# A change to a kernel

A Trainium2 kernel in raw Bass. Each change is traced through the code before it is run; then its result is given, and at the end why.

## The inputs

From the reference program:

~~~python
D_MODEL = 2048
BATCH = 1
SEQ = 256
DEPTH = 1
CHUNK = 64
EPS = 1e-6
ATTN_WIDTH = D_MODEL // 2
HEAD_DIM = 64
N_Q_HEADS = ATTN_WIDTH // HEAD_DIM
N_KV_HEADS = max(1, N_Q_HEADS // 8)
Q_PER_KV = N_Q_HEADS // N_KV_HEADS
WINDOW = 128
WINDOW_CHUNKS = max(1, WINDOW // CHUNK)
KEY_BLOCK = WINDOW_CHUNKS * CHUNK
RET_WIDTH = D_MODEL - ATTN_WIDTH
RET_HEAD_DIM = 256
N_RET_HEADS = RET_WIDTH // RET_HEAD_DIM
D_FF = 4 * D_MODEL
KV_WIDTH = N_KV_HEADS * HEAD_DIM
IN_COLS = ATTN_WIDTH + 2 * KV_WIDTH + 4 * RET_WIDTH
N_MOD = 6
kernel_name = "hybrid_swa_sink_retention_block"
_drawn_inputs = setup_inputs
def setup_inputs(seed: int = 0) -> dict:
    key = jax.random.key(seed)
    ks = jax.random.split(key, 16)
    f32 = jnp.float32
    nrm = lambda k, shape, s: jax.random.normal(k, shape, f32) * s
    return {
        "x": nrm(ks[0], (BATCH, SEQ, D_MODEL), 1.0),
        "c": nrm(ks[1], (BATCH, D_MODEL), 1.0),
        "w_ada": nrm(ks[2], (DEPTH, D_MODEL, N_MOD * D_MODEL), 0.5 * D_MODEL ** -0.5),
        "b_ada": nrm(ks[3], (DEPTH, N_MOD * D_MODEL), 0.01),
        "g_mix": 1.0 + nrm(ks[4], (DEPTH, D_MODEL), 0.02),
        "w_in": nrm(ks[5], (DEPTH, D_MODEL, IN_COLS), D_MODEL ** -0.5),
        "beta_attn": 1.0 + nrm(ks[6], (DEPTH, ATTN_WIDTH), 0.02),
        "sinks": nrm(ks[7], (DEPTH, N_Q_HEADS), 1.0),
        "g_ret": 1.0 + nrm(ks[8], (DEPTH, RET_WIDTH), 0.02),
        "w_out": nrm(ks[9], (DEPTH, D_MODEL, D_MODEL), D_MODEL ** -0.5),
        "g_ffn": 1.0 + nrm(ks[10], (DEPTH, D_MODEL), 0.02),
        "w1": nrm(ks[11], (DEPTH, D_MODEL, D_FF), D_MODEL ** -0.5),
        "w2": nrm(ks[12], (DEPTH, D_FF, D_MODEL), D_FF ** -0.5),
        "g_final": 1.0 + nrm(ks[13], (D_MODEL,), 0.02),
    }
def setup_inputs(seed=0):
    import zlib
    import numpy as np
    out = dict(_drawn_inputs(seed))
    spreads = {}
    factors = {'b_ada': 2.878,
     'g_mix': 5.408,
     'beta_attn': 25.723,
     'sinks': 8.0,
     'g_ret': 38.336,
     'g_ffn': 18.901,
     'g_final': 7.88}
    for name, (base, spread) in spreads.items():
        noise = np.random.default_rng([zlib.crc32(name.encode()), seed]).standard_normal(out[name].shape)
        drawn = base * np.exp(spread * noise) if base else spread * noise
        out[name] = __import__('jax').numpy.asarray(drawn.astype(out[name].dtype))
    for name, factor in factors.items():
        out[name] = (out[name] * factor).astype(out[name].dtype)
    return out
~~~

## The kernel

This version passes the check below. Parts that the changes do not touch are left out, as marked.

~~~python
from contextlib import ExitStack
import numpy as np
import concourse.bass as bass
from concourse import mybir
F32 = mybir.dt.float32
F32R = mybir.dt.float32r
ACT = mybir.ActivationFunctionType
ALU = mybir.AluOpType
AX_X = mybir.AxisListType.X
P = 128
D = 2048
T = 256
TT = T // P
KT = D // P
# ... lines 15 to 17 left out
ATTN = D // 2
RET_HEAD = 256
RET_HEADS = (D - ATTN) // RET_HEAD
PAIRS = ATTN // P
FF = 4 * D
# ... lines 23 to 28 left out
STRIPS = D // TOK_COLS
# ... lines 30 to 32 left out
KR0 = QR0 + D - ATTN
VR0 = KR0 + D - ATTN
GR0 = VR0 + D - ATTN
# ... lines 36 to 45 left out
J_B = len(w_in_jobs(0, []))
J_BQ, J_BGR = J_B + 1, J_B + 8
J_OA = J_BGR + 3
J_V = next(j for j, job in enumerate(JOBS) if job[1:] == (VR0 + TOK_COLS, 0, KT))
J_OR = J_OA + STRIPS
J_MLP = J_OR + STRIPS
OPEN = 4
N_GROUPS = [2] + [nk // (8 if kind == "feat" else 4) for kind, _, _, nk in JOBS[1:]]
GROUPS = [(j, q) for q in range(2) for j in range(OPEN)] + [(j, q) for j in range(OPEN, len(JOBS)) for q in range(N_GROUPS[j])]
FIRST = [GROUPS.index((j, 0)) for j in range(len(JOBS))]
LAST_GROUP = [GROUPS.index((j, N_GROUPS[j] - 1)) for j in range(len(JOBS))]
G_B, G_OA = FIRST[J_B], FIRST[J_OA]
SUPER = FF // D
G_MLP = len(GROUPS)
F_JOBS = D // FEAT_COLS
T_GROUPS = 4
SH1, SC1, GT1, SH2, SC2, GT2 = (n * D for n in range(6))
MOD_UNITS = [(GT1, 1), (SC2, 0), (GT2, 1)]
ACC_OF = (None, 0, 1, 1, 0)
PRE = 5 * KT
BIASES = (None, 32, 32, 48, 48)
CHUNKS = [(0, 2), (2, 2), (4, 2), (6, 2), (8, 2), (10, 2), (12, 4)]
SEGMENTS = [(0, 4), (4, 4), (8, 8)]
CHUNKS_BEFORE = [0, 2, 4, 7]
def values_group(b):
    return FIRST[J_BQ] + 7 + 2 * b
def tiles_before(g):
    second = min(KT, (0, 0, 4, 6)[g] if g < OPEN else KT)
    return KT + second + min(KT, max(0, 16 * (g - OPEN) // 15)) + min(2 * KT, max(0, (g - G_B + 1) * 8 // 9))
ITEMS = [("tile", n) for n in range(KT)]
for _g in range(G_MLP):
    while sum(i[0] == "tile" for i in ITEMS) < tiles_before(_g):
        ITEMS.append(("tile", sum(i[0] == "tile" for i in ITEMS)))
    if _g - 2 in [values_group(b) for b in range(PAIRS)]:
        ITEMS += [("row", _g - 2 - values_group(0)), ("row", _g - 1 - values_group(0))]
    ITEMS.append(("group", _g))
ITEM_OF_GROUP = [i for i, item in enumerate(ITEMS) if item[0] == "group"]
ITEM_OF_TILE = [i for i, item in enumerate(ITEMS) if item[0] == "tile"]
ITEM_OF_ROW = [i for i, item in enumerate(ITEMS) if item[0] == "row"]
READY = [max(0, i + 1 - KT) for i in range(len(ITEMS))]
FILLS = [sum(i % SLOTS == slot for i in range(len(ITEMS))) for slot in range(SLOTS)]
V_MIX, V_FFN, V_BETA, V_GRET, V_C = 0, 16, 32, 40, 48
def key_count(t):
    return P * (t + 1)
def build(nc, x, c, w_ada, b_ada, g_mix, w_in, beta_attn, sinks, g_ret, w_out, g_ffn, w1, w2,
          g_final, consts, decay_in, out):
    with ExitStack() as ctx:
        base = 16512
        place = {"at": base}
        def region(kib):
            at = place["at"]
            place["at"] += int(kib * 1024)
            return at
        def sb(name, shape, dt, offset):
            return nc.alloc_sbuf_tensor_at(name, shape, dt, offset=offset)
        def sem(name):
            return ctx.enter_context(nc.semaphore(name))
        x_sb = sb("x_sb", [P, TT, D], F32, region(16))
        act_hl = sb("act_hl", [P, KT, 2 * T], F32R, region(32))
        early_sums = sb("early_sums", [P, TOK_COLS], F32, place["at"] - 8192)
        y_at = region(32)
        xn_T = sb("xn_T", [P, KT, T], F32, y_at)
        xn2 = sb("xn2", [P, TT, D], F32, y_at + 16384)
        gate = sb("gate", [P, TT, D - ATTN], F32, y_at)
        qk_ret = sb("qk_ret", [P, 2 * PAIRS, T], F32, y_at + 16384)
        y_part = sb("y_part", [P, TT, D], F32, y_at + 16384)
        rows = sb("rows", [P, TOK_COLS], F32, y_at + 8192)
        h2_T = sb("h2_T", [P, KT, T], F32, y_at)
        hid_hl = sb("hid_hl", [P, KT, 2 * T], F32R, y_at)
        stage_at = region(48)
        stage = sb("stage", [P, SLOTS, G], F32, stage_at)
        gate_rows = sb("gate_rows", [P, 2, D], F32, stage_at + STAGES * G * 4)
        w_hi = sb("w_hi", [P, 2, G], F32R, region(16))
        w_lo = sb("w_lo", [P, 2, G], F32R, region(16))
        acc = sb("acc", [P, 2, D], F32, region(16))
        r_at = region(16)
        q_T = sb("q_T", [P, PAIRS, T], F32, r_at)
        v_ret = sb("v_ret", [P, 2, TT, TOK_COLS], F32, r_at + 8192)
        f_acc = sb("f_acc", [P, TT, D], F32, r_at)
        k_dup = sb("k_dup", [P, 2, T], F32, region(2))
        v_att = sb("v_att", [P, TT, KV_COLS], F32, region(1))
        p_at = region(6)
        tmp_at = region(3)
        probs = [sb("probs_even", [P, 768], F32, p_at), sb("probs_odd", [P, 768], F32, tmp_at)]
        probs_T = sb("probs_T", [P, 768], F32, p_at + 3072)
        diag = sb("diag", [P, TT, P], F32, p_at)
        decay = sb("decay", [P, RET_HEADS, 384], F32, p_at)
        tmp = sb("tmp", [P, 2, T], F32, tmp_at)
        vec_rows = sb("vec_rows", [64, P], F32, tmp_at)
        cst = sb("cst", [P, P + 384], F32, region(2))
        ident, dist = cst[:, 0:P], cst[:, P:P + 384]
        ones = sb("ones", [P, P], F32, region(0.5))
        small = sb("small", [P, 348], F32, region(348 / 256))
# ... lines 139 to 145 left out
        rstd = small[:, 216:218]
# ... lines 147 to 161 left out
        ps = ctx.enter_context(nc.psum_tensor("ps", [P, 4, 512], F32))
        vec_loaded, x_loaded, cst_loaded, sinks_loaded = map(sem, ("vec_loaded", "x_loaded", "cst_loaded", "sinks_loaded"))
        decay_loaded, gfin_loaded, out_stored = map(sem, ("decay_loaded", "gfin_loaded", "out_stored"))
        bias_loaded = [sem(f"bias_loaded{n}") for n in range(2)]
        stage_full = [sem(f"stage_full{n}") for n in range(SLOTS)]
        gate_rows_full = [sem(f"gate_rows_full{n}") for n in range(2)]
        hi_ready = sem("hi_ready")
        lo_ready = sem("lo_ready")
        group_used = sem("group_used")
        evacuated = sem("evacuated")
        cross_copied = sem("cross_copied")
        acc_zeroed, gate_rows_used, ones_set, inv_ready = map(
            sem, ("acc_zeroed", "gate_rows_used", "ones_set", "inv_ready"))
        vec_turned, vec_ready, mod_summed, mod_ready = map(sem, ("vec_turned", "vec_ready", "mod_summed", "mod_ready"))
        squares, normed, turned, turned_out = map(sem, ("squares", "normed", "turned", "turned_out"))
        h_ready, mod_hi, act_ready = map(sem, ("h_ready", "mod_hi", "act_ready"))
        kv_spread, kv_ready, scaled_keys = map(sem, ("kv_spread", "kv_ready", "scaled_keys"))
        scores_done, logits_ready, exp_done, probs_ready = map(sem, ("scores_done", "logits_ready", "exp_done", "probs_ready"))
        probs_turned, probs_T_ready, pv_done, att_hi, att_ready = map(
            sem, ("probs_turned", "probs_T_ready", "pv_done", "att_hi", "att_ready"))
        qk_done, qk_decayed, gate_silu, ret_done, ret_normed = map(
            sem, ("qk_done", "qk_decayed", "gate_silu", "ret_done", "ret_normed"))
        ret_turned, ret_hi, ret_ready = map(sem, ("ret_turned", "ret_hi", "ret_ready"))
        gate_spread, gate_copied, x_updated, hid_f32, hid_hi, hid_ready, act_out = map(
            sem, ("gate_spread", "gate_copied", "x_updated", "hid_f32", "hid_hi", "hid_ready", "act_out"))
        vec_step = sem("vec_step")
        out_ready = sem("out_ready")
        f_zeroed = sem("f_zeroed")
        var_ready, std_ready = map(sem, ("var_ready", "std_ready"))
        x_normed = sem("x_normed")
        rows_loaded, rows_summed = map(sem, ("rows_loaded", "rows_summed"))
        first_rows_done = sem("first_rows_done")
        tile_summed, tile_added, early_loaded, early_added, quarters_summed, quarters_copied = map(
            sem, ("tile_summed", "tile_added", "early_loaded", "early_added", "quarters_summed", "quarters_copied"))
        gained = sem("gained")
        w_ada_v = w_ada[0].rearrange("(k p) n -> p k n", p=P)
        w_in_v = w_in[0].rearrange("(k p) n -> p k n", p=P)
        w_out_v = w_out[0].rearrange("(k p) n -> p k n", p=P)
        w1_v = w1[0].rearrange("(k p) n -> p k n", p=P)
        w2_v = w2[0].rearrange("(k p) n -> p k n", p=P)
        x_v = x[0].rearrange("(t p) n -> p t n", p=P)
        out_v = out[0].rearrange("(t p) n -> p t n", p=P)
        def group_source(j, q):
            kind, c0, k0, nk = JOBS[j]
            if kind == "feat":
                n = nk // N_GROUPS[j]
                return w_in_v[:, k0 + n * q:k0 + n * (q + 1), c0:c0 + FEAT_COLS]
            w = w_in_v if kind in ("tok", "wide") else w_out_v
            return w[:, k0 + 4 * q:k0 + 4 * q + 4, c0:c0 + TOK_COLS]
        def group_width(g):
            j = GROUPS[g][0]
            return JOBS[j][3] // N_GROUPS[j] * (FEAT_COLS if JOBS[j][0] == "feat" else TOK_COLS)
        def tile_width(n):
            return 2 * SEGMENTS[n // KT][1] * P if n < 3 * KT else D
        def bank_view(b):
            return ps_job[:, b, :] if b < 4 else ps[:, b - 4, :]
        def banks(j):
            if j in (1, 2):
                return [0, 1] if j == 1 else [4, 5]
            if j in (0, OPEN - 1):
# ... lines 222 to 250 left out
        def _(sp):
# ... lines 252 to 257 left out
            for i, (what, n) in enumerate(ITEMS):
# ... lines 259 to 261 left out
                elif what == "tile" or what == "row":
                    k, c0 = n % KT, MOD_UNITS[n // KT - 3][0] if what == "tile" else SH2
                    src = w_ada[0, k * P:(k + 1) * P, c0:c0 + D].rearrange("p (a n) -> p a n", a=1)
# ... lines 265 to 277 left out
            def w1_block(s, g0, m0=0):
                with sp.Fori(m0, F_JOBS // 2) as m:
                    w1_groups(s * D + m * (2 * FEAT_COLS), g0 + m * 4)
            def w2_block(s, g0, with_ada):
                def job(n, n_static):
                    if with_ada:
                        sp.wait_ge(gate_rows_used, s * 4 + (3 + n_static))
                        rows = w_ada_v[:, bass.ds(s * 4 + (4 + n_static), 1), GT2:GT2 + D].rearrange("p a n -> p (a n)")
# ... lines 286 to 296 left out
            def load_gate_rows(m):
# ... lines 298 to 301 left out
                sp.dma_start(gate_rows[:, m % 2, :], w_ada[0, m * P:(m + 1) * P, GT2:GT2 + D]).then_inc(gate_rows_full[m % 2], 16)
# ... lines 303 to 313 left out
            half = slice(0, D // 2)
            sp.wait_ge(out_ready, 1)
            sp.dma_start(out_v[:, 0, half], f_acc[:, 0, half]).then_inc(out_stored, 16)
            for t in range(TT):
# ... lines 318 to 320 left out
                sp.dma_start(out_v[:, t, D // 2:D], f_acc[:, t, D // 2:D]).then_inc(out_stored, 16)
            sp.wait_ge(out_stored, 16 * 2 * TT)
        @block.gpsimd
        def _(pool):
# ... lines 325 to 358 left out
            pool.dma_start(acc[:, 0, :], g_final.rearrange("(a n) -> a n", a=1).to_broadcast([P, D])).then_inc(gfin_loaded, 16)
# ... lines 360 to 363 left out
        def _(act):
# ... lines 365 to 370 left out
            act.dma_start(x_sb[:, :, :], x_v).then_inc(x_loaded, 16)
            act.dma_start(sink_row, sinks.to_broadcast([P, 16])).then_inc(sinks_loaded, 16)
            act.wait_ge(x_loaded, 16)
            for t in range(TT):
                nc.scalar.activation(act_hl[:, 4 * t:4 * t + 4, :], x_sb[:, t, :].rearrange("p (k n) -> p k n", k=4), ACT.Square,
# ... lines 376 to 421 left out
            def row_squares(n, junk):
                for t in range(TT):
                    act.wait_ge(x_updated, squared[0] - TT + 1)
                    act.wait_ge(squares, squared[0])
                    nc.scalar.activation(junk, x_sb[:, t, n * 512:(n + 1) * 512], ACT.Square,
# ... lines 427 to 442 left out
            def exps(b):
                act.wait_ge(logits_ready, b + 1)
                for t in range(TT):
                    nk, at = key_count(t), 256 * t
                    for e in range(2):
                        s = slice(at + e * nk, at + (e + 1) * nk)
# ... lines 449 to 451 left out
            def normalise(b):
                act.wait_ge(inv_ready, b + 1)
                for t in range(TT):
                    nk, at = key_count(t), 256 * t
                    for e in range(2):
                        s = slice(at + e * nk, at + (e + 1) * nk)
# ... lines 458 to 478 left out
            for g, (j, q) in enumerate(GROUPS):
# ... lines 480 to 491 left out
                if g == OPEN:
# ... lines 493 to 505 left out
                if g in (LAST_GROUP[J_BGR] + 3, LAST_GROUP[J_BGR + 1] + 3):
                    n = (g - LAST_GROUP[J_BGR] - 3) // 2
                    act.wait_ge(evacuated, J_BGR + n + 1)
                    cols = slice(n * TOK_COLS, (n + 1) * TOK_COLS)
# ... lines 510 to 562 left out
            def w2_block(g0, fill0, n_last, last):
                for jj in range(STRIPS):
                    for q in range(T_GROUPS):
                        u = 4 * jj + q
                        round_group(g0 + u, u % STAGES, u % 2, fill0(q) + jj)
                        if jj == 0 and q == 0:
                            hidden_cross(n_last, g0, (PB + 1) % 2)
                        if jj == 0 and q == 1:
                            hidden_head(n_last, KT - 2)
                        if last and jj > 0 and q == 1:
                            row_squares(jj - 1, act_hl[:, 0, :])
                        if last and q == 2:
                            if jj == 0:
                                act.wait_ge(hid_ready, n_last + 1)
                            copy_gate(jj, STRIPS + jj + 1)
            with act.Fori(0, SUPER - 1) as s:
                g0 = G_MLP + 16 + s * 32
                w2_block(g0, lambda q: fills(G_MLP + 16, q) + s * 8, 7 + s * 8, False)
                g1 = G_MLP + 32 + s * 32
                fill1 = lambda u: fills(G_MLP + 32, u) + s * 8
                n1 = 8 + s * 8
                w1_first(n1, g1, fill1, True)
                w1_rest(n1, g1, fill1)
            gl = G_MLP + 16 + 32 * (SUPER - 1)
            w2_block(gl, lambda q: fills(gl, q), 8 * SUPER - 1, True)
            row_squares(STRIPS - 1, act_hl[:, 0, :])
            root(std, mean_sq, 4)
            act.wait_ge(normed, 2)
            act.wait_ge(gained, STRIPS - 1)
            nc.scalar.activation(f_acc[:, 1, 0:D // 2], f_acc[:, 1, 0:D // 2], ACT.Copy, scale=rstd[:, 1:2]).then_inc(act_out, 1)
            act.wait_ge(act_out, 1)
            act.dma_start(out_v[:, 1, 0:D // 2], f_acc[:, 1, 0:D // 2]).then_inc(out_stored, 16)
            third = slice(2 * TOK_COLS, 3 * TOK_COLS)
            nc.scalar.activation(f_acc[:, 1, third], f_acc[:, 1, third], ACT.Copy, scale=rstd[:, 1:2]).then_inc(act_out, 1)
        @block.tensor
        def _(pe):
            pe.wait_ge(vec_loaded, 80)
            pe.wait_ge(cst_loaded, 16)
            nc.tensor.transpose(ps[:, 0, 0:64], vec_rows[:, :], ident[0:64, 0:64]).then_inc(vec_turned, 1)
            def turn_normed(rounds):
                for r in rounds:
                    if r == 0:
                        pe.wait_ge(vec_ready, 1)
                    if r >= 4:
                        pe.wait_ge(turned_out, r - 3)
                    for e in range(2):
                        for t in range(TT):
                            k = 2 * r + e
                            last = nc.tensor.matmul(ps[:, r % 4, e * T + t * P:e * T + (t + 1) * P], x_sb[:, t, k * P:(k + 1) * P],
                                                    diag[:, t, :], start=True, stop=True)
                    last.then_inc(turned, 1)
            def sum_early(k):
                item = ITEM_OF_TILE[k]
                pe.wait_ge(stage_full[item % SLOTS], 16 * (item // SLOTS + 1))
                for n in range(4):
                    last = nc.tensor.matmul(ps_job[32 * n:32 * n + 32, 3, 0:2 * P], vec_T[:, V_C + k:V_C + k + 1].to_broadcast([P, 32]),
                                            stage[:, item % SLOTS, n * 2 * P:(n + 1) * 2 * P], start=(k == 0), stop=False)
                last.then_inc(tile_summed, 1)
            def sum_early_added():
                pe.wait_ge(tile_added, KT // 2)
                for n in range(4):
                    last = nc.tensor.matmul(ps_job[32 * n:32 * n + 32, 3, 0:2 * P], ones[:, 0:32], acc[:, 0, (4 + n) * 2 * P:(5 + n) * 2 * P],
                                            start=False, stop=True)
                last.then_inc(tile_summed, 1)
            pe.wait_ge(vec_ready, 1)
            for k in range(0, 12, 2):
                sum_early(k)
            pe.wait_ge(normed, 1)
            turn_normed(range(4))
            for k in range(12, KT, 2):
                sum_early(k)
            pe.wait_ge(ones_set, 1)
            sum_early_added()
            def turn_second(r):
                pe.wait_ge(x_normed, r // 2 + 1)
                if r >= 4:
                    pe.wait_ge(h_ready, KT + 2 * (r - 4) + 2)
                for e in range(2):
                    for t in range(TT):
                        k = 2 * r + e
                        last = nc.tensor.transpose(ps[:, r % 4, e * T + t * P:e * T + (t + 1) * P], xn2[:, t, k * P:(k + 1) * P], ident)
                last.then_inc(turned, 1)
            def sum_mod(a, bank, col):
                for k in range(KT):
                    last = nc.tensor.matmul(ps[:, bank, col + k:col + k + 1], acc[:, a, k * P:(k + 1) * P], ones[:, 0:1], start=True, stop=True)
                last.then_inc(mod_summed, 1)
            def sum_quarters(dst, a, cols):
                for n in range(4):
                    last = nc.tensor.matmul(dst[32 * n:32 * n + 32, 0:cols], ones[:, 0:32], acc[:, a, n * cols:(n + 1) * cols],
                                            start=True, stop=True)
                last.then_inc(quarters_summed, 1)
            def turn_quarters(dst, chunks):
                for m in range(chunks):
                    o = dst[:, 0:4 * chunks].rearrange("p (n m) -> p n m", m=chunks)[:, :, m]
                    last = nc.tensor.matmul(o, early_sums[:, m * P:(m + 1) * P], ident.rearrange("p (n c) -> p n c", c=32)[:, :, 0], start=True, stop=True)
                last.then_inc(mod_summed, 1)
            pe.wait_ge(early_added, 1)
            turn_quarters(ps_job[:, 3, 2 * P:3 * P], 2)
            def narrow_group(k0, n, ring, bank, first_group, last_group):
                for k in range(n):
                    for i, (k_chunk, _) in enumerate(CHUNKS):
                        if k_chunk == k0 + k:
                            pe.wait_ge(act_ready, i + 1)
                    for e in range(2):
                        o = bank_view(bank)[:, e * T:(e + 1) * T]
                        ws = slice(k * FEAT_COLS + e * P, k * FEAT_COLS + (e + 1) * P)
                        opens, closes = first_group and k == 0 and e == 0, last_group and k == n - 1
                        nc.tensor.matmul(o, w_hi[:, ring, ws], act_hl[:, k0 + k, 0:T], start=opens, stop=False, skip_group_check=True)
# ... lines 671 to 673 left out
            def feature_tile(kt, ring, pair):
                for e in range(2):
                    ws = slice(kt % 8 * FEAT_COLS + e * P, kt % 8 * FEAT_COLS + (e + 1) * P)
                    nc.tensor.matmul(ps_job[:, 2 * pair + e, :], w_hi[:, ring, ws], act_hl[:, kt, :], start=(kt == 0), stop=False)
                for e in range(2):
                    ws = slice(kt % 8 * FEAT_COLS + e * P, kt % 8 * FEAT_COLS + (e + 1) * P)
# ... lines 680 to 682 left out
            def wide_group(k0, ring, bank, first_group, last_group):
                for k in range(4):
                    a_hi, a_lo = act_hl[:, k0 + k, 0:T], act_hl[:, k0 + k, T:2 * T]
                    for e in range(4):
                        o = bank_view(bank + e // 2)[:, e % 2 * T:(e % 2 + 1) * T]
                        ws = slice(k * TOK_COLS + e * P, k * TOK_COLS + (e + 1) * P)
# ... lines 689 to 697 left out
            def token_group(src, k0, ring, pair, first_group, last_group, rows_first=False, half_turn=False):
                steps = [(k, t) for t in range(TT) for k in range(4)] if rows_first else [(k, t) for k in range(4) for t in range(TT)]
                for k, t in steps:
# ... lines 701 to 714 left out
            def spread_kv():
                pe.wait_ge(evacuated, J_B + 1)
                for e in range(2):
                    for half in range(2):
                        last = nc.tensor.matmul(ps[half * 64:half * 64 + 64, 0, e * T:(e + 1) * T], ident[:, e * 64:e * 64 + 64],
                                                tmp[:, 0, :], start=True, stop=True, skip_group_check=True)
                last.then_inc(kv_spread, 1)
                for t in range(TT):
                    last = nc.tensor.transpose(ps[:, 1, t * P:(t + 1) * P], tmp[:, 1, t * P:(t + 1) * P], ident)
# ... lines 724 to 737 left out
            def turn_probs(b):
# ... lines 739 to 742 left out
                for e in range(2):
                    for m in range(2):
                        s = slice(256 + e * 256 + m * P, 256 + e * 256 + (m + 1) * P)
                        nc.tensor.transpose(ps[:, 2, e * 256 + m * P:e * 256 + (m + 1) * P], probs[b % 2][:, s], ident)
                for e in range(2):
                    last = nc.tensor.transpose(ps[:, 3, e * P:(e + 1) * P], probs[b % 2][:, e * P:(e + 1) * P], ident)
                last.then_inc(probs_turned, 1)
            def probs_values(b):
                pe.wait_ge(probs_T_ready, 2 * b + 2)
                kv = slice(64 * (b // 4), 64 * (b // 4) + 64)
                for e in range(2):
                    o = ps[64 * e:64 * e + 64, 3, 256:512]
                    nc.tensor.matmul(o[:, 0:P], v_att[:, 0, kv], probs_T[:, e * P:(e + 1) * P], start=True, stop=True)
                    for m in range(2):
                        s = slice(256 + e * 256 + m * P, 256 + e * 256 + (m + 1) * P)
# ... lines 758 to 771 left out
            def turn_rows():
                for m in range(4):
                    o = ps[:, 2, 0:KT].rearrange("p (n m) -> p n m", m=4)[:, :, m]
                    last = nc.tensor.matmul(o, rows[:, m * P:(m + 1) * P], ident.rearrange("p (n c) -> p n c", c=32)[:, :, 0], start=True, stop=True)
# ... lines 776 to 788 left out
            def turn_ret(h):
                pe.wait_ge(ret_normed, h + 1)
                for e in range(2):
                    for t in range(TT):
                        last = nc.tensor.transpose(ps[:, h, e * T + t * P:e * T + (t + 1) * P],
                                                   gate[:, t, (2 * h + e) * P:(2 * h + e + 1) * P], ident)
# ... lines 795 to 797 left out
            for g, (j, q) in enumerate(GROUPS):
# ... lines 799 to 819 left out
                if g == OPEN - 1:
# ... lines 821 to 834 left out
                if pair_at(g, 1) is not None:
                    scores(pair_at(g, 1))
                if g == G_OA:
                    pe.wait_ge(att_ready, PAIRS)
                    pe.wait_ge(lo_ready, READY[ITEM_OF_ROW[KT - 1]])
                    for h in range(RET_HEADS):
                        ret_qk(h)
                if g == G_OA + 1:
                    pe.wait_ge(qk_decayed, RET_HEADS)
                    pe.wait_ge(evacuated, J_OA)
                    for h in range(RET_HEADS):
                        ret_values(h)
                if g in (G_OA + 4, G_OA + 5):
                    turn_ret(2 * (g - G_OA - 4))
                    turn_ret(2 * (g - G_OA - 4) + 1)
                if j >= J_OR - 1 and j < J_MLP - 1 and q == 1:
                    n = j + 1 - J_OR
                    if n == 0:
                        pe.wait_ge(ret_ready, 2 * RET_HEADS)
                        pe.wait_ge(lo_ready, READY[ITEM_OF_TILE[4 * KT - 1]])
                    if n >= 2:
                        pe.wait_ge(gate_copied, n - 1)
                    spread_gate(n, n % 2)
            PB = J_MLP % 2
            turn_rows()
            pe.wait_ge(lo_ready, READY[ITEM_OF_TILE[5 * KT - 1]])
            sum_mod(0, 3)
            for r in range(4):
                if r == 2:
                    pe.wait_ge(mod_ready, 5)
                turn_second(r)
            for r in range(8):
                if r % 4 == 0:
                    pe.wait_ge(lo_ready, PRE + 1 + G_MLP + r // 4)
                if r == 0:
                    pe.wait_ge(evacuated, J_MLP - 1)
                pe.wait_ge(act_ready, len(CHUNKS) + r + 1)
                for kt in (2 * r, 2 * r + 1):
                    last = feature_tile(kt, r // 4, PB)
                if r % 4 == 3:
                    last.then_inc(group_used, 1)
                if r < 4:
                    turn_second(r + 4)
            def w1_job(g, j, jj):
                for q in range(2):
                    u = 2 * jj + q
                    pe.wait_ge(lo_ready, PRE + 1 + u + g)
                    if q == 0:
                        pe.wait_ge(evacuated, j - 1 + jj)
                    feature_group(8 * q, u % 2, (PB + jj) % 2)
            def w1_block(g0, j0, m0=0):
                with pe.Fori(m0, F_JOBS // 2) as m:
                    for jj in range(2):
                        w1_job(g0 + m * 4, j0 + m * 2, jj)
# ... lines 889 to 913 left out
        def _(dve):
            steps = [0]
            def link(ins):
                steps[0] += 1
                ins.then_inc(vec_step, 1)
                dve.wait_ge(vec_step, steps[0])
# ... lines 920 to 922 left out
            def sum_tile(n):
# ... lines 924 to 929 left out
                nc.vector.scalar_tensor_tensor(out=acc[:, a, 0:cols], in0=stage[:, item % SLOTS, 0:cols], scalar=vec_T[:, V_C + k:V_C + k + 1],
                                               in1=acc[:, a, 0:cols], op0=ALU.mult, op1=ALU.add).then_inc(lo_ready, 1)
# ... lines 932 to 936 left out
            def row_norm(total, roots):
                nc.vector.tensor_scalar(mean_sq, total, 1.0 / D, EPS, ALU.mult, ALU.add).then_inc(var_ready, 1)
                dve.wait_ge(std_ready, roots)
                link(nc.vector.reciprocal(rstd, std))
                return refine(rstd, mean_sq, newton[:, 0:2])
            def refine(r, v, step):
                link(nc.vector.tensor_tensor(step, r, r, ALU.mult))
                link(nc.vector.scalar_tensor_tensor(out=step, in0=step, scalar=-0.5, in1=v, op0=ALU.mult, op1=ALU.mult))
                return nc.vector.scalar_tensor_tensor(out=r, in0=step, scalar=1.5, in1=r, op0=ALU.add, op1=ALU.mult)
            def make_diag():
                for t in range(TT):
                    last = nc.vector.tensor_scalar(diag[:, t, :], ident, rstd[:, t:t + 1], None, ALU.mult)
                    if t == 0:
                        link(last)
                last.then_inc(normed, 1)
            def add_early(k):
                item = ITEM_OF_TILE[k]
                dve.wait_ge(stage_full[item % SLOTS], 16 * (item // SLOTS + 1))
                total, tile, c_k = acc[:, 0, D // 2:D], stage[:, item % SLOTS, 0:D // 2], vec_T[:, V_C + k:V_C + k + 1]
                if k == 1:
                    nc.vector.tensor_scalar(total, tile, c_k, None, ALU.mult).then_inc(tile_added, 1)
                    return
                dve.wait_ge(tile_added, k // 2)
                nc.vector.scalar_tensor_tensor(out=total, in0=tile, scalar=c_k, in1=total, op0=ALU.mult, op1=ALU.add).then_inc(tile_added, 1)
# ... lines 961 to 965 left out
            make_diag()
# ... lines 967 to 971 left out
            for t in range(TT):
                nc.vector.tensor_copy(s4[:, :, t, :], sink_row.rearrange("p (b e) -> p b e", e=2))
                link(nc.vector.tensor_scalar(n4[:, :, t, :], sink_row.rearrange("p (b e) -> p b e", e=2), -1.0, None, ALU.mult))
            def take_modulation(s):
# ... lines 976 to 978 left out
                nc.vector.scalar_tensor_tensor(out=scale1[:, k:k + nk], in0=sums[:, nk:2 * nk], scalar=1.0, in1=vec_T[:, V_MIX + k:V_MIX + k + nk],
                                               op0=ALU.add, op1=ALU.mult).then_inc(mod_ready, 1)
# ... lines 981 to 992 left out
            def modulate_first(s):
                k0, n = CHUNKS[CHUNKS_BEFORE[s]]
                for k in range(k0, k0 + n):
                    nc.vector.tensor_scalar(xn_T[:, k, :], xn_T[:, k, :], scale1[:, k:k + 1], shift1[:, k:k + 1],
                                            ALU.mult, ALU.add).then_inc(h_ready, 1)
# ... lines 998 to 1011 left out
            def logits(b):
                dve.wait_ge(scores_done, b + 1)
                for t in range(TT):
                    nk, at = key_count(t), 256 * t
                    for e in range(2):
                        h = 2 * b + e
                        slope = 2.0 ** (-8.0 * (h + 1) / (2 * PAIRS))
                        last = nc.vector.scalar_tensor_tensor(out=probs[b % 2][:, at + e * nk:at + (e + 1) * nk], in0=dist[:, P * t:P * t + nk],
                                                              scalar=float(np.float32(slope)), in1=ps[:, e, P * t:P * t + nk],
                                                              op0=ALU.mult, op1=ALU.add)
                        if (t, e) != (TT - 1, 1):
                            steps[0] += 1
                            last.then_inc(vec_step, 1)
                link(last)
                for t in range(TT):
                    nk, at = key_count(t), 256 * t
                    last = nc.vector.tensor_reduce(mx[:, 2 * t:2 * t + 2], probs[b % 2][:, at:at + 2 * nk].rearrange("p (e n) -> p e n", e=2), AX_X, ALU.max)
                    if t == 0:
                        steps[0] += 1
                        last.then_inc(vec_step, 1)
                link(last)
                link(nc.vector.scalar_tensor_tensor(out=nmax, in0=mx, scalar=-1.0, in1=nsink4[:, 4 * b:4 * b + 4], op0=ALU.mult, op1=ALU.min))
# ... lines 1034 to 1038 left out
            def attention_tail(b):
                dve.wait_ge(att_hi, b + 1)
                nc.vector.scalar_tensor_tensor(out=act_hl[:, b, T:2 * T], in0=ps[:, 3, 256:512], scalar=vec_T[:, V_BETA + b:V_BETA + b + 1],
                                               in1=act_hl[:, b, 0:T].bitcast(F32), op0=ALU.mult, op1=ALU.subtract).then_inc(att_ready, 1)
            def group_stats():
                for h in range(RET_HEADS):
                    dve.wait_ge(ret_done, h + 1)
                    for t in range(TT):
                        i = 2 * h + t
                        steps[0] += 1
                        nc.vector.bn_stats(bn6[:, 6 * i:6 * i + 6], ps[:, h, t * 256:(t + 1) * 256]).then_inc(vec_step, 1)
                dve.wait_ge(vec_step, steps[0])
                for i in range(2 * RET_HEADS):
                    steps[0] += 1
                    nc.vector.bn_aggr(bn2[:, 2 * i:2 * i + 2], bn6[:, 6 * i:6 * i + 6]).then_inc(vec_step, 1)
                dve.wait_ge(vec_step, steps[0])
                nc.vector.tensor_scalar(gn_var, bn2.rearrange("p (i m) -> p i m", m=2)[:, :, 1], EPS, None, ALU.add).then_inc(var_ready, 1)
            def group_norm(h):
# ... lines 1057 to 1061 left out
                for t in range(TT):
                    i = 2 * h + t
                    s = gate[:, t, h * RET_HEAD:(h + 1) * RET_HEAD]
                    steps[0] += 1
                    nc.vector.scalar_tensor_tensor(out=s, in0=ps[:, h, t * 256:(t + 1) * 256], scalar=bn2[:, 2 * i:2 * i + 1],
                                                   in1=s, op0=ALU.subtract, op1=ALU.mult).then_inc(vec_step, 1)
                dve.wait_ge(vec_step, steps[0])
                for t in range(TT):
                    i = 2 * h + t
                    s = gate[:, t, h * RET_HEAD:(h + 1) * RET_HEAD]
                    last = nc.vector.tensor_scalar(s, s, gn_rstd[:, i:i + 1], None, ALU.mult)
                    if t == 0:
                        steps[0] += 1
                        last.then_inc(vec_step, 1)
                last.then_inc(ret_normed, 1)
            def retention_tail(h):
                dve.wait_ge(ret_hi, 2 * h + 2)
                for e in range(2):
                    k = 2 * h + e
                    nc.vector.scalar_tensor_tensor(out=act_hl[:, PAIRS + k, T:2 * T], in0=ps[:, h, e * T:(e + 1) * T],
                                                   scalar=vec_T[:, V_GRET + k:V_GRET + k + 1], in1=act_hl[:, PAIRS + k, 0:T].bitcast(F32),
                                                   op0=ALU.mult, op1=ALU.subtract).then_inc(ret_ready, 1)
            def gated_strip(part, n, spread):
                s = slice(n * 512, (n + 1) * 512)
                dve.wait_ge(gate_copied, spread)
                gate_n = tmp.rearrange("p a n -> p (a n)")
                steps[0] += 1
                for t in range(TT):
                    last = nc.vector.tensor_tensor(part[:, t, s], part[:, t, s], gate_n, ALU.mult)
                    if t == 0:
                        last.then_inc(vec_step, 1)
                link(last)
                link(nc.vector.tensor_tensor(x_sb[:, :, s], x_sb[:, :, s], part[:, :, s], ALU.add))
            def add_residual(part, n, j, pair, used, rows=None):
                s = slice(n * 512, (n + 1) * 512)
# ... lines 1097 to 1101 left out
                steps[0] += 1
                nc.vector.tensor_tensor(part[:, 0, s], ps_job[:, 2 * pair, :], gate_n, ALU.mult).then_inc(vec_step, 1)
                if rows is not None:
                    dve.wait_ge(vec_step, steps[0])
                    nc.vector.tensor_tensor(x_sb[:, 0, s], x_sb[:, 0, s], part[:, 0, s], ALU.add).then_inc(x_updated, 1)
                    dve.wait_ge(group_used, used)
                nc.vector.tensor_tensor(part[:, 1, s], ps_job[:, 2 * pair + 1, :], gate_n, ALU.mult).then_inc(evacuated, 1)
                if rows is None:
                    dve.wait_ge(vec_step, steps[0])
                    nc.vector.tensor_tensor(x_sb[:, 0, s], x_sb[:, 0, s], part[:, 0, s], ALU.add).then_inc(x_updated, 1)
                dve.wait_ge(evacuated, j + 1)
                nc.vector.tensor_tensor(x_sb[:, 1, s], x_sb[:, 1, s], part[:, 1, s], ALU.add).then_inc(x_updated, 1)
            def add_projected(n, j, pair):
                s = slice(n * 512, (n + 1) * 512)
# ... lines 1116 to 1122 left out
                steps[0] += 1
                for t in range(TT):
                    last = nc.vector.tensor_tensor(y_part[:, t, s], y_part[:, t, s], gate_n, ALU.mult)
                    if t == 0:
                        last.then_inc(vec_step, 1)
                link(last)
                nc.vector.tensor_tensor(x_sb[:, :, s], x_sb[:, :, s], y_part[:, :, s], ALU.add).then_inc(x_updated, TT)
# ... lines 1130 to 1143 left out
            for g, (j, q) in enumerate(GROUPS):
# ... lines 1145 to 1149 left out
                if g == OPEN:
# ... lines 1151 to 1156 left out
                if g == OPEN:
# ... lines 1158 to 1170 left out
                if pair_at(g, 4) is not None:
                    invert_sums(pair_at(g, 4))
                if g == G_B + 3:
                    dve.wait_ge(kv_spread, 2)
                    nc.vector.tensor_copy(v_att[:, :, :], ps[:, 1, 0:256].rearrange("p (t n) -> p t n", t=2)).then_inc(kv_ready, 1)
                if pair_at(g, 3) is not None:
                    logits(pair_at(g, 3))
                if g == G_OA + 2:
                    dve.wait_ge(decay_loaded, 16)
                    for h in range(RET_HEADS):
                        dve.wait_ge(qk_done, h + 1)
                        nc.vector.tensor_tensor(decay[:, h, :], ps[:, h, 0:384], decay[:, h, :], ALU.mult).then_inc(qk_decayed, 1)
                if g == G_OA + 3:
                    group_stats()
                if g in (G_OA + 4, G_OA + 5):
                    group_norm(2 * (g - G_OA - 4))
                    group_norm(2 * (g - G_OA - 4) + 1)
                if g in (G_OA + 6, G_OA + 7):
                    retention_tail(2 * (g - G_OA - 6))
                    retention_tail(2 * (g - G_OA - 6) + 1)
                if j == J_MLP - 1 and q == 1:
                    gated_strip(y_part, STRIPS - 1, STRIPS)
            split_group(G_MLP, 0, 0, G_MLP + 1)
            take_out(J_MLP - 1)
            dve.wait_ge(squares, 2 + 2 * STRIPS)
            link(nc.vector.tensor_reduce(bn2[:, 0:2], sq_sum.rearrange("p (t n) -> p t n", t=TT), AX_X, ALU.add))
            link(row_norm(bn2[:, 0:2], 3))
            def normalise_quarter(q):
                s = slice(q * 512, (q + 1) * 512)
                for t in range(TT):
                    last = nc.vector.tensor_scalar(xn2[:, t, s], x_sb[:, t, s], rstd[:, t:t + 1], None, ALU.mult)
                    if t == 0:
                        steps[0] += 1
                        last.then_inc(vec_step, 1)
                last.then_inc(x_normed, 1)
            def split_hidden(r):
                ks = slice(2 * r, 2 * r + 2)
                dve.wait_ge(h_ready, KT + 2 * r + 2)
                nc.vector.tensor_copy(act_hl[:, ks, 0:T], h2_T[:, ks, :]).then_inc(mod_hi, 1)
                dve.wait_ge(mod_hi, len(CHUNKS) + r + 1)
                nc.vector.tensor_tensor(act_hl[:, ks, T:2 * T], h2_T[:, ks, :], act_hl[:, ks, 0:T].bitcast(F32),
                                        ALU.subtract).then_inc(act_ready, 1)
            normalise_quarter(0)
            dve.wait_ge(mod_summed, 5)
            nc.vector.tensor_copy(shift2, ps[:, 2, 0:KT]).then_inc(mod_ready, 1)
            nc.vector.scalar_tensor_tensor(out=scale2, in0=ps[:, 3, 0:KT], scalar=1.0, in1=vec_T[:, V_FFN:V_FFN + KT],
                                           op0=ALU.add, op1=ALU.mult).then_inc(mod_ready, 1)
            normalise_quarter(1)
            for r in range(8):
                split_hidden(r)
                if r < 2:
                    normalise_quarter(2 + r)
                if r == 3:
                    split_group(G_MLP + 1, 1, 1, G_MLP + 2)
            PB = J_MLP % 2
            def hidden(n, crossed, j_done, pair):
                sum_cross(tmp[:, :, :], pair, crossed)
                dve.wait_ge(evacuated, j_done)
                nc.vector.scalar_tensor_tensor(out=tmp[:, :, :], in0=tmp[:, :, :], scalar=0.0, in1=tmp[:, :, :],
                                               op0=ALU.max, op1=ALU.mult).then_inc(hid_f32, 1)
            def hidden_tail(n, k0):
                dve.wait_ge(hid_hi, n + 1)
                nc.vector.tensor_tensor(hid_hl[:, bass.ds(k0, 2), T:2 * T], tmp[:, :, :], hid_hl[:, bass.ds(k0, 2), 0:T].bitcast(F32),
                                        ALU.subtract).then_inc(hid_ready, 1)
            def add_strip(jj, used, pair):
                s = slice(jj * 512, (jj + 1) * 512)
                dve.wait_ge(group_used, used)
                dve.wait_ge(f_zeroed, 1)
                nc.vector.tensor_tensor(f_acc[:, :, s], f_acc[:, :, s], ps_job[:, 2 * pair:2 * pair + 2, :], ALU.add).then_inc(evacuated, 1)
            def sum_gate_rows(slot, k, fill, summed):
                dve.wait_ge(gate_rows_full[slot], 16 * fill)
                if isinstance(summed, int) and summed == 0:
                    dve.wait_ge(bias_loaded[1], 64)
                else:
                    dve.wait_ge(gate_rows_used, summed)
                nc.vector.scalar_tensor_tensor(out=acc[:, 1, :], in0=gate_rows[:, slot, :], scalar=vec_T[:, bass.ds(V_C + k, 1)],
                                               in1=acc[:, 1, :], op0=ALU.mult, op1=ALU.add).then_inc(gate_rows_used, 1)
            def w1_two(n0, g0, j0, m, first=False):
                for jj in range(2):
# ... lines 1250 to 1275 left out
            def apply_gain(n):
                cols = slice(n * 512, (n + 1) * 512)
                dve.wait_ge(gfin_loaded, 16)
                dve.wait_ge(x_updated, TT * (STRIPS + n + 1))
                for t in range(TT):
                    last = nc.vector.tensor_tensor(f_acc[:, t, cols], x_sb[:, t, cols], acc[:, 0, cols], ALU.mult)
                    if t == 0:
                        steps[0] += 1
                        last.then_inc(vec_step, 1)
# ... lines 1285 to 1317 left out
            row_norm(bn2[:, 0:2], 4).then_inc(normed, 1)
            dve.wait_ge(normed, 2)
            dve.wait_ge(gained, STRIPS - 1)
            half, third, fourth = slice(0, D // 2), slice(2 * TOK_COLS, 3 * TOK_COLS), slice(3 * TOK_COLS, D)
            nc.vector.tensor_scalar(f_acc[:, 0, half], f_acc[:, 0, half], rstd[:, 0:1], None, ALU.mult).then_inc(out_ready, 1)
            nc.vector.tensor_scalar(f_acc[:, 0, third], f_acc[:, 0, third], rstd[:, 0:1], None, ALU.mult).then_inc(out_ready, 1)
            for t in range(TT):
                nc.vector.scalar_tensor_tensor(out=f_acc[:, t, fourth], in0=x_sb[:, t, fourth], scalar=rstd[:, t:t + 1],
                                               in1=acc[:, 0, fourth], op0=ALU.mult, op1=ALU.mult).then_inc(out_ready, 1)
# ... lines 1327 to 1345 left out
def kernel(**inputs):
# ... lines 1347 to 1352 left out
    out = nc.dram_tensor("out_y", (1, T, D), F32, kind="ExternalOutput").ap()
# ... lines 1354 to 1356 left out
~~~

## The check

Each version is built for the chip and then run in the instruction-level simulator with its race detector on. The run must end, and the outputs must be finite and agree with the reference within bounds. A version can fail by a data race, a semaphore race, a deadlock, NaN or inf, wrong values, a read of memory that it has not written, or a refusal by the build. The simulator fills memory that was never written with NaN and refuses most reads of bytes that still belong to an earlier tile.

## Change 1, to the kernel above

~~~diff
--- before.py
+++ after.py
@@ -105,7 +105,6 @@
         early_sums = sb("early_sums", [P, TOK_COLS], F32, place["at"] - 8192)
         y_at = region(32)
         xn_T = sb("xn_T", [P, KT, T], F32, y_at)
-        xn2 = sb("xn2", [P, TT, D], F32, y_at + 16384)
         gate = sb("gate", [P, TT, D - ATTN], F32, y_at)
         qk_ret = sb("qk_ret", [P, 2 * PAIRS, T], F32, y_at + 16384)
         y_part = sb("y_part", [P, TT, D], F32, y_at + 16384)
@@ -188,7 +187,6 @@
         out_ready = sem("out_ready")
         f_zeroed = sem("f_zeroed")
         var_ready, std_ready = map(sem, ("var_ready", "std_ready"))
-        x_normed = sem("x_normed")
         rows_loaded, rows_summed = map(sem, ("rows_loaded", "rows_summed"))
         first_rows_done = sem("first_rows_done")
         tile_summed, tile_added, early_loaded, early_added, quarters_summed, quarters_copied = map(
@@ -587,7 +585,7 @@
             w2_block(gl, lambda q: fills(gl, q), 8 * SUPER - 1, True)
             row_squares(STRIPS - 1, act_hl[:, 0, :])
             root(std, mean_sq, 4)
-            act.wait_ge(normed, 2)
+            act.wait_ge(normed, 3)
             act.wait_ge(gained, STRIPS - 1)
             nc.scalar.activation(f_acc[:, 1, 0:D // 2], f_acc[:, 1, 0:D // 2], ACT.Copy, scale=rstd[:, 1:2]).then_inc(act_out, 1)
             act.wait_ge(act_out, 1)
@@ -634,13 +632,13 @@
             pe.wait_ge(ones_set, 1)
             sum_early_added()
             def turn_second(r):
-                pe.wait_ge(x_normed, r // 2 + 1)
                 if r >= 4:
                     pe.wait_ge(h_ready, KT + 2 * (r - 4) + 2)
                 for e in range(2):
                     for t in range(TT):
                         k = 2 * r + e
-                        last = nc.tensor.transpose(ps[:, r % 4, e * T + t * P:e * T + (t + 1) * P], xn2[:, t, k * P:(k + 1) * P], ident)
+                        last = nc.tensor.matmul(ps[:, r % 4, e * T + t * P:e * T + (t + 1) * P], x_sb[:, t, k * P:(k + 1) * P],
+                                                diag[:, t, :], start=True, stop=True)
                 last.then_inc(turned, 1)
             def sum_mod(a, bank, col):
                 for k in range(KT):
@@ -859,6 +857,7 @@
             turn_rows()
             pe.wait_ge(lo_ready, READY[ITEM_OF_TILE[5 * KT - 1]])
             sum_mod(0, 3)
+            pe.wait_ge(normed, 2)
             for r in range(4):
                 if r == 2:
                     pe.wait_ge(mod_ready, 5)
@@ -1195,14 +1194,6 @@
             dve.wait_ge(squares, 2 + 2 * STRIPS)
             link(nc.vector.tensor_reduce(bn2[:, 0:2], sq_sum.rearrange("p (t n) -> p t n", t=TT), AX_X, ALU.add))
             link(row_norm(bn2[:, 0:2], 3))
-            def normalise_quarter(q):
-                s = slice(q * 512, (q + 1) * 512)
-                for t in range(TT):
-                    last = nc.vector.tensor_scalar(xn2[:, t, s], x_sb[:, t, s], rstd[:, t:t + 1], None, ALU.mult)
-                    if t == 0:
-                        steps[0] += 1
-                        last.then_inc(vec_step, 1)
-                last.then_inc(x_normed, 1)
             def split_hidden(r):
                 ks = slice(2 * r, 2 * r + 2)
                 dve.wait_ge(h_ready, KT + 2 * r + 2)
@@ -1210,16 +1201,13 @@
                 dve.wait_ge(mod_hi, len(CHUNKS) + r + 1)
                 nc.vector.tensor_tensor(act_hl[:, ks, T:2 * T], h2_T[:, ks, :], act_hl[:, ks, 0:T].bitcast(F32),
                                         ALU.subtract).then_inc(act_ready, 1)
-            normalise_quarter(0)
+            make_diag()
             dve.wait_ge(mod_summed, 5)
             nc.vector.tensor_copy(shift2, ps[:, 2, 0:KT]).then_inc(mod_ready, 1)
             nc.vector.scalar_tensor_tensor(out=scale2, in0=ps[:, 3, 0:KT], scalar=1.0, in1=vec_T[:, V_FFN:V_FFN + KT],
                                            op0=ALU.add, op1=ALU.mult).then_inc(mod_ready, 1)
-            normalise_quarter(1)
             for r in range(8):
                 split_hidden(r)
-                if r < 2:
-                    normalise_quarter(2 + r)
                 if r == 3:
                     split_group(G_MLP + 1, 1, 1, G_MLP + 2)
             PB = J_MLP % 2
~~~

### Trace

1. The diff, hunk by hunk.
 - Line 108: drops `xn2` (`y_at + 16384`, sharing bytes with `y_part` and `qk_ret`).
 - Line 191: drops semaphore `x_normed`.
 - ACT end: `act.wait_ge(normed, 2)` becomes 3.
 - `turn_second`: the `x_normed` wait goes; transposes of `xn2` become matmuls of `x_sb` by `diag`, into the same banks `r % 4`.
 - PE after `sum_mod(0, 3)`: adds `pe.wait_ge(normed, 2)`.
 - DVE: `normalise_quarter` and its four calls go; `make_diag()` is called once in place of the first.

2. New operand legality. `turn_second` now has the form of `turn_normed`: stationary `x_sb[:, t, k*P:(k+1)*P]` [128, 128], moving `diag[:, t, :]` [128, 128], both F32 in SBUF, output 128 columns of a PSUM bank. Since the product is `x.T @ diag(rstd)`, it gives the transposed and scaled tile. Four groups share one bank, each with `start=True`; the clear touches bits and not data, and nothing accumulates, so the four disjoint column ranges survive. The values come out right.

3. Are the bytes of `diag` free for a second write? `diag` holds 1024 bytes at `p_at`, where `decay` (6144 bytes) and `probs_even` also live. The last printed user is retention: DVE scales `decay[:, h, :]` in place with `qk_decayed`, PE waits `qk_decayed` for all heads and then runs `ret_values`. The body of `ret_values` is left out, but `group_stats` on DVE waits `ret_done` up to 4 and precedes the second `make_diag` in program order. PE completes matmuls in order, so PE's uses through `ret_done` are over. The overwrite is ordered.

4. Is `diag` complete when PE reads it? In `make_diag`, t=0 is linked through `vec_step`, and t=1 carries `normed`. The first call takes `normed` to 1 and the second to 2. PE waits for 2 before r=0, so both halves have landed. `rstd` is ordered before `make_diag` by `link(row_norm(bn2[:, 0:2], 3))`.

5. Is `x_sb` final when PE reads it? DVE waits `squares` at 2 + 2*4 = 10 before the reduction. Each `squares` increment follows an ACT read of a strip and half that first waited on `x_updated`. Thus all eight updates precede `normed` = 2, and PE inherits that order. The later writes to `x_sb` at the end of the FFN come after `split_hidden`, which waits on `h_ready`; the ACT lines between `turned` and `h_ready` are left out, but feature groups following all turns in PE order also feed `group_used` waits such as the one in `add_residual`. That closes write-after-read.

6. Do the removed `x_normed` waits carry anything else? They stood for r = 0..7 at values 1,1,2,2,3,3,4,4. Value 2 also implied that DVE had read the modulation sums from banks 2 and 3, because `normalise_quarter(1)` came after those reads. PE keeps `if r == 2: pe.wait_ge(mod_ready, 5)`, which guards exactly the overwrite of banks 2 and 3. For r=4..7 the kept wait is `h_ready` at KT+2, +4, +6, +8, meaning ACT has drained the bank. No bank is left open.

7. Can the new wait deadlock? PE issues `turn_rows`, `sum_mod(0, 3)`, then waits `normed` = 2. DVE reaches `make_diag` before `dve.wait_ge(mod_summed, 5)`, and needs only `squares` and `std_ready` ahead of it; the old `x_normed` = 1 wait had the same dependency. After `make_diag`, DVE needs `mod_summed`, which PE has already issued. There is no cycle.

8. The space freed by `xn2` is aliased space, so later addresses do not move. The upper half of `hid_hl` loses one earlier occupant, which only relaxes it.

9. Every other printed use of `normed` must now be recounted, since the count has grown by one. Increments: first `make_diag` 1, second `make_diag` 2, final `row_norm(bn2[:, 0:2], 4).then_inc(normed, 1)` 3. Waits: PE 1 for the first turns; PE 2, new; ACT 3, updated. On DVE at the end the printed lines are
 `row_norm(bn2[:, 0:2], 4).then_inc(normed, 1)`
 `dve.wait_ge(normed, 2)`
 `dve.wait_ge(gained, STRIPS - 1)`
 and then `tensor_scalar(f_acc[:, 0, half], ..., rstd[:, 0:1], ...)`.
 No hunk touches that DVE wait.

10. With numbers: before the change the final `refine` took `normed` from 1 to 2, so waiting for 2 waited for the write of `rstd`. Now `normed` has stood at 2 since before the FFN. The wait passes immediately, while the last instruction of `refine`, `scalar_tensor_tensor(out=r, ...)` with `r` = `rstd`, may still be in flight.

11. Does another line order that write before the read? `refine` returns its last instruction unlinked; its sole printed increment is `normed` to 3. The wait on `gained` is for 3. Some `gained` lines are left out, but no instruction printed between the `rstd` write and the read increments it. The only printed consumer of `normed` = 3 is ACT, whose next signals are `act_out` and `out_stored`, neither awaited here by DVE. No link falls between the two instructions.

12. Does DVE queue order suffice? The Trainium skill says the Vector engine's drain does not make a same-engine read-after-write safe: a [P,1] statistic used as the very next op's per-partition scalar was measured stale throughout. This is that pattern: `rstd[:, 0:1]` written, then read as a pointer scalar with only a satisfied wait between. The `third` scaling and the `fourth` strip products read `rstd` the same way without a later wait.

13. Ranking: the `diag` reuse, the PSUM reuse and the PE waits all close. The stale threshold on DVE leaves the write of `rstd` and its read unordered on every schedule, so the race detector should report it in the final normalisation. Wrong values would be a consequence of that same race; no separate value error or hang precedes it. The forecast is a data race on `rstd` within the vector engine.

Verdict before the run: it fails with a data race (chance of passing: 4 in 100).

### Result

The version failed with a data race.

~~~text
RaceCondition: Single-core race (core 0)
READ(small_78) without proper synchronization with prior op WRITE(small_78) which is DVE instruction #658, but this READ is only synchronized with DVE instructions through #657.
Prior Instruction I-7030 : DVE TensorScalarPtr wait:S[vec_step]>=145 out=[dt.float32@small_78_set+216:[[348, 128], [1, 2]]] in=[dt.float32@small_78_set+338:[[348, 128], [1, 2]], 1.5, dt.float32@small_78_set+216:[[348, 128], [1, 2]]] op0=AluOpType.add reverse0=False op1=AluOpType.mult reverse1=False apply_transpose=False is_tensor_scalar_addr=False is_scalar_tensor_tensor=True is_tensor_tensor_scan=False negate_second_output=False  update:S[normed]++1
Current Instruction I-7033 : DVE TensorScalarPtr wait:S[gained]>=3 out=[dt.float32@f_acc_66_set:[[4096, 128], [1, 1024]]] in=[dt.float32@f_acc_66_set:[[4096, 128], [1, 1024]], dt.float32@small_78_set+216:[[348, 128], [1, 1]]] op0=AluOpType.mult reverse0=False op1=AluOpType.bypass reverse1=False apply_transpose=False is_tensor_scalar_addr=False is_scalar_tensor_tensor=False is_tensor_tensor_scan=False negate_second_output=False  update:S[out_ready]++1
~~~

## Trying a fix

Steps 9 to 12 found this fault: I-7030 is the last instruction of `refine`, writing `rstd` (`small` from 216) and taking `normed` to 3; I-7033 reads `rstd[:, 0:1]` after `dve.wait_ge(normed, 2)`, already met. The repair must raise that wait to 3.

~~~diff
--- before.py
+++ after.py
@@ -1305,5 +1305,5 @@
             link(nc.vector.tensor_reduce(bn2[:, 0:2], sq_sum.rearrange("p (t n) -> p t n", t=TT), AX_X, ALU.add))
             row_norm(bn2[:, 0:2], 4).then_inc(normed, 1)
-            dve.wait_ge(normed, 2)
+            dve.wait_ge(normed, 3)
             dve.wait_ge(gained, STRIPS - 1)
             half, third, fourth = slice(0, D // 2), slice(2 * TOK_COLS, 3 * TOK_COLS), slice(3 * TOK_COLS, D)
~~~

The two `make_diag` calls and the final `row_norm` bring `normed` to exactly 3, so the wait can be met and covers the write of `rstd` before all three kinds of later read. ACT already waits for 3, and the PE waits of 1 and 2 match their calls. The remaining risk is a fault hidden behind the first: a left-out use of `diag`'s bytes or of `normed`. Earlier parts had already run without a report, which makes that small. Chance of passing: 90 in 100.

The patched version passed the check.

The pass confirms that raising DVE's wait to 3 orders the last write of `rstd` before the scalings and the `fourth` products. It does not test a chip, where the patched version was not run. The patch cures the fault and gives up nothing of the change: the second `make_diag()` and the matmuls by `diag` stay. The printed waits on `normed` show no other place to mend. The word "must" in the try is too strong: a semaphore of its own for the second `make_diag()`, with the new PE wait moved to it and ACT's and DVE's last waits on `normed` at 2, would order the same write and reads (not run).

## Why change 1 failed

The deciding rule comes from the message and the Trainium skill: a DVE read needs a wait or an explicit drain that covers the earlier DVE write, and the drain that follows every DVE op by itself does not supply it. Before the change the same wait for 2 protected these lines, because the final increment was the one that made 2. The skill measured a `[P,1]` statistic from `tensor_reduce` read stale by the next op, so a chip would likely be harmed too (not run).

The trace in hindsight. The forecast was right. Steps 9 to 12 decided it.

Step 5, "Each `squares` increment follows" a wait on `x_updated`, is likely false: of the 10, two belong to the opening pass, which waits for `x_loaded`; the increments themselves are left out. Step 7, "needs only `squares` and `std_ready` ahead", is false: `split_group` and `take_out` stand before `make_diag` in DVE order, and `link` adds `vec_step` waits.

Steps 3 and 5 leaned on left-out bodies, and step 11 on left-out `gained` lines. The message settles step 11 by showing synchronization only through #657; for steps 3 and 5, the patched version ran to the end with no race reported.

To carry over. When a change adds or removes an increment of a semaphore that is counted over the whole kernel, recount every later wait on it, including waits on the same engine that guard a read-after-write on VectorE.
